# A change to a kernel

A Trainium2 kernel in Tile. Each change is traced through the code before it is run; then its result is given, and at the end why.

## The inputs

From the reference program:

~~~python
D_MODEL = 1024
BATCH = 1
SEQ = 1024
DEPTH = 2
DEC_BATCH = 1
DEC_SEQ = 512
PAST_LEN = 128
N_META = 16
HEAD_DIM = 64
BLOCK = 128
WINDOW = 128
ROPE_THETA = 10000.0
EPS = 1e-6
NEG_INF = -1e30
A_WIDTH = D_MODEL // 2
A_HEADS = A_WIDTH // HEAD_DIM
A_KV_HEADS = A_HEADS // 4
A_GROUP = A_HEADS // A_KV_HEADS
B_WIDTH = D_MODEL - A_WIDTH
B_VDIM = 2 * HEAD_DIM
B_HEADS = B_WIDTH // B_VDIM
MIX_WIDTH = A_WIDTH + B_WIDTH
A_Q = A_HEADS * HEAD_DIM
A_KV = A_KV_HEADS * HEAD_DIM
B_QK = 2 * B_HEADS * HEAD_DIM
IN_SIZES = (A_Q, A_KV, A_KV, A_WIDTH, B_QK, B_QK, B_WIDTH, B_WIDTH)
IN_WIDTH = A_Q + 2 * A_KV + A_WIDTH + 2 * B_QK + 2 * B_WIDTH
kernel_name = 'hymba_style_window_gqa_diff_attn_encoder'
_drawn_inputs = setup_inputs
def setup_inputs(seed: int = 0) -> dict:
    key = jax.random.key(seed)
    ks = jax.random.split(key, 14)
    f32 = jnp.float32
    return {
        'x_prompt': jax.random.normal(ks[0], (BATCH, SEQ, D_MODEL), f32),
        'x_sample': jax.random.normal(ks[1], (DEC_BATCH, DEC_SEQ, D_MODEL), f32),
        'meta_tokens': jax.random.normal(ks[2], (N_META, D_MODEL), f32),
        'w_in': jax.random.normal(ks[3], (DEPTH, D_MODEL, IN_WIDTH), f32) * D_MODEL ** -0.5,
        'w_out': jax.random.normal(ks[4], (DEPTH, MIX_WIDTH, D_MODEL), f32) * MIX_WIDTH ** -0.5,
        'pre_norm_g': 1.0 + 0.02 * jax.random.normal(ks[5], (DEPTH, D_MODEL), f32),
        'post_norm_g': 1.0 + 0.02 * jax.random.normal(ks[6], (DEPTH, D_MODEL), f32),
        'sink_logits': 0.5 * jax.random.normal(ks[7], (DEPTH, A_HEADS), f32),
        'lambda_q1': 0.1 * jax.random.normal(ks[8], (DEPTH, HEAD_DIM), f32),
        'lambda_k1': 0.1 * jax.random.normal(ks[9], (DEPTH, HEAD_DIM), f32),
        'lambda_q2': 0.1 * jax.random.normal(ks[10], (DEPTH, HEAD_DIM), f32),
        'lambda_k2': 0.1 * jax.random.normal(ks[11], (DEPTH, HEAD_DIM), f32),
        'subln_g': 1.0 + 0.02 * jax.random.normal(ks[12], (DEPTH, B_VDIM), f32),
    }
def setup_inputs(seed=0):
    import zlib
    import numpy as np
    out = dict(_drawn_inputs(seed))
    spreads = {}
    factors = {}
    for name, (base, spread) in spreads.items():
        noise = np.random.default_rng([zlib.crc32(name.encode()), seed]).standard_normal(out[name].shape)
        drawn = base * np.exp(spread * noise) if base else spread * noise
        out[name] = __import__('jax').numpy.asarray(drawn.astype(out[name].dtype))
    for name, factor in factors.items():
        out[name] = (out[name] * factor).astype(out[name].dtype)
    return out
~~~

## The kernel

This version passes the check below. Parts that the changes do not touch are left out, as marked.

~~~python
import heapq
import math
from contextlib import ExitStack
import numpy as np
import concourse.bass as bass
import concourse.tile as tile
from concourse import mybir
from concourse._compat import with_exitstack
from concourse.masks import make_identity
F32 = mybir.dt.float32
F32R = mybir.dt.float32r
AF = mybir.ActivationFunctionType
ALU = mybir.AluOpType
AX = mybir.AxisListType.X
PSUM = bass.MemoryType.PSUM
DRAM = bass.MemoryType.DRAM
D = 1024
META = 16
LP = 1040
LS = 528
T = LP + LS
EPS = 1e-6
NL = 2
LAMBDA_INIT = [0.8 - 0.6 * math.exp(-0.3 * l) for l in range(NL)]
CH = [(0, 392), (392, 392), (784, 392), (1176, 392)]
CN = 392
OCH = [
# ... lines 28 to 30 left out
SEQ = [(0, LP), (LP, LS)]
NE = 26
BOOST_W = 1000
BOOST_M = 1000
BOOST_E = 0
O0 = "b0123 s0 s1 f0 s2 p0 f1 n0 s3 p1 f2 n1 p2 f3 n2 p3 n3"
O1 = "b0123 s0 s1 f0 s2 p0 f1 s3 p1 f2 p2 f3 p3"
OUT_ORDER = (O0, O1)
RES = (1, 1)
FH = (1, 1)
UNITS = ((0, 1, 2, 3, 4, 5), (0, 1, 2, 3, 4, 5))
ONLY = 2
def even_tiles(t0, n, m):
    out = []
    o = 0
    while o < n:
        s = min(m, n - o)
        out.append((t0 + o, s))
        o += s
    return out
KT = [even_tiles(0, LP, 116), even_tiles(0, LS, 106)]
QG = [
    [
        [even_tiles(0, LP, 116)[a:b] for a, b in ((0, 2), (2, 4), (4, 6), (6, 9))],
        [even_tiles(0, LS, 106)[0:2], even_tiles(0, LS, 106)[2:5]],
    ],
    [
        [even_tiles(META, 1024, 128)[i:i + 2] for i in (0, 2, 4, 6)],
        [even_tiles(META, 512, 128)[0:2], even_tiles(META, 512, 128)[2:4]],
    ],
]
def column_order():
    order = []
    kinds = []
    def add(kind, cols):
        order.extend(cols)
        kinds.append(kind)
    def halves(bases, f):
        return [b + 32 * f + r for b in bases for r in range(32)]
    AQ, AK, AV, AG, BQ, BK, BV, BG = 0, 512, 640, 768, 1280, 1792, 2304, 2816
    add(("ak",), [AK + 64 * j + 32 * f + r for f in range(2) for j in range(2) for r in range(32)])
    add(("av",), [AV + i for i in range(128)])
    for g in range(2):
        heads = [AQ + 64 * (4 * g + i) for i in range(4)]
# ... lines 75 to 85 left out
COLS, KINDS = column_order()
ROWS = np.array(
# ... lines 88 to 90 left out
ENG = ("PE", "ACT", "DVE", "POOL", "SP")
def _size(pat, shape, kw):
    lhs, rhs = pat.split("->")
    def groups(t):
# ... lines 95 to 106 left out
    dims = dict(kw)
    for g, n in zip(groups(lhs), shape):
        known = 1
        free = None
# ... lines 111 to 124 left out
class Buf:
    def __init__(self, shape, dt, pool, ap=None, space="SB"):
        self.shape, self.dt, self.pool, self.ap, self.space = tuple(shape), dt, pool, ap, space
        self.acc = []
        self.left = 0
        self.stream = None
        self.live = pool is None
class View:
    def __init__(self, buf, shape, dt, chain, box, dims):
        self.buf, self.shape, self.dtype, self.chain, self.box, self.dims = buf, tuple(shape), dt, chain, box, dims
    def __getitem__(self, idx):
# ... lines 136 to 138 left out
        shape, box, dims = [], list(self.box), []
# ... lines 140 to 151 left out
        return View(self.buf, shape, self.dtype, self.chain + [("get", idx)], box,
                    None if self.dims is None else dims)
    def rearrange(self, pat, **kw):
        return View(self.buf, _size(pat, self.shape, kw), self.dtype,
                    self.chain + [("rearrange", pat, kw)], self.box, None)
    def bitcast(self, dt):
        return View(self.buf, self.shape, dt, self.chain + [("bitcast", dt)], self.box, self.dims)
    def to_broadcast(self, shape):
        return View(self.buf, shape, self.dtype, self.chain + [("to_broadcast", shape)], self.box, None)
    def partition_broadcast(self, n):
        return View(self.buf, (n,) + self.shape, self.dtype, self.chain + [("partition_broadcast", n)], self.box, None)
    def get(self):
        ap = self.buf.ap
        for c in self.chain:
            if c[0] == "get":
                ap = ap[c[1]]
            elif c[0] == "rearrange":
                ap = ap.rearrange(c[1], **c[2])
            else:
                ap = getattr(ap, c[0])(c[1])
        return ap
def view(buf):
    return View(buf, buf.shape, buf.dt, [], [(0, n) for n in buf.shape], list(range(len(buf.shape))))
def _real(x):
    return x.get() if isinstance(x, View) else x
class Op:
    pass
class Recorder:
    SYNC_TO = {"PE": 0.3, "ACT": 0.16, "DVE": 0.18, "POOL": 0.18, "SP": 0.15}
    SAME = {"PE": 0.0, "ACT": 0.143, "DVE": 0.127, "POOL": 0.102, "SP": 0.0}
    def __init__(self, nc):
        self.ops = []
        self.group = None
        self.stream = "dense"
        self.boost = 0
        self.extra = []
        self.last = None
        self.tensor = Engine(self, "PE", nc.tensor)
        self.vector = Engine(self, "DVE", nc.vector)
        self.scalar = Engine(self, "ACT", nc.scalar)
        self.gpsimd = Engine(self, "POOL", nc.gpsimd)
        self.sync = Engine(self, "SP", nc.sync)
    def call(self, forms, reads, writes, nbytes=0):
# ... lines 195 to 203 left out
        for eng, cost, one in forms:
# ... lines 205 to 212 left out
        return o
    def macro(self):
        rec = self
        class G:
            def __enter__(s):
                rec.group = Op()
                rec.group.alts = {}
            def __exit__(s, *a):
                rec.group = None
        return G()
    def any(self, *forms):
        got = [e.form(name, args, kw) for e, name, args, kw in forms]
        return self.call([g[0] for g in got], got[0][1], got[0][2])
    def any_tt(self, out, a, b, op):
        return self.any((self.vector, "tensor_tensor", (out, a, b), dict(op=op)),
                        (self.gpsimd, "tensor_tensor", (out, a, b), dict(op=op)))
    def any_copy(self, out, in_, scale=None):
        if scale is None:
            return self.any((self.scalar, "activation", (out, in_, AF.Copy), {}),
                            (self.vector, "tensor_copy", (out, in_), {}))
        return self.any((self.scalar, "activation", (out, in_, AF.Copy), dict(scale=scale)),
                        (self.vector, "tensor_scalar", (out, in_, scale, None), dict(op0=ALU.mult)))
# ... lines 235 to 249 left out
    def schedule(self):
# ... lines 251 to 257 left out
        free = {e: 0.0 for e in ENG}
# ... lines 259 to 265 left out
        def push(o):
            for e in o.alts:
                heapq.heappush(ready[e], (o.prio, o.seq, o))
# ... lines 269 to 354 left out
        if done != len(ops):
            raise RuntimeError(f"order stuck at {done} of {len(ops)}: " + str(
                {p.name: (cap.get(p), p.bufs, len(w)) for p, w in waiting.items()}))
        self.makespan = t
        return order
    def emit(self):
        for o in self.schedule():
            for b in o.new:
                b.ap = b.pool.tile(b.shape, b.dt)
            for fn, args, kw in o.calls:
                fn(*[_real(a) for a in args], **{k: _real(a) for k, a in kw.items()})
class Pool:
    def __init__(self, tp, name, bufs, space):
        self.tp, self.name, self.bufs, self.space = tp, name, bufs, space
        self.fifo = name not in ("ps_t", "ps_d", "sm", "rb", "ru", "rw", "st")
        self.queue = {}
    def tile(self, shape, dt):
        return self.tp.tile(list(shape), dt, tag=self.name, name=self.name)
class Engine:
    def __init__(self, rec, eng, raw):
        self.rec, self.eng, self.raw = rec, eng, raw
    def form(self, name, args, kw):
        fn = getattr(self.raw, name)
        outs = [kw["out"]] if "out" in kw else [args[0]]
        if kw.get("accum_out") is not None:
            outs.append(kw["accum_out"])
        reads = [v for v in list(args) + list(kw.values())
                 if isinstance(v, View) and not any(v is o for o in outs)]
        if name == "matmul" and not kw["start"]:
            reads.append(outs[0])
        n = 1
        for k in outs[0].shape[1:]:
            n *= k
        ps = any(isinstance(v, View) and v.buf.space == bass.MemoryType.PSUM for v in reads + outs)
        if name == "dma_start":
            cost = 0.0
        elif self.eng == "PE":
            if name == "transpose":
                cost = 0.109
            elif kw["lhsT"].dtype == F32R:
                cost = max(n / 2400 + 0.004, 0.109)
            else:
                cost = max(n / 600, 0.4)
        elif self.eng == "ACT":
            cost = (0.055 if ps else 0.095) + n * 0.000833 + (0.185 if "accum_out" in kw else 0.0)
            if isinstance(kw.get("scale"), View):
                cost += 0.055
        elif self.eng == "DVE":
            if name in ("tensor_reduce", "tensor_tensor_reduce"):
                src = kw["in_"] if "in_" in kw else kw["in0"]
                n = 1
                for k in src.shape[1:]:
                    n *= k
                cost = 0.066 + n * 0.001042 + (0.06 if name == "tensor_tensor_reduce" else 0.0)
            elif name == "reciprocal":
                cost = 0.064 + n * 0.0073
            elif name in ("tensor_copy", "tensor_scalar", "memset") and not ps:
                cost = 0.064 + n * 0.00052
            else:
                cost = 0.066 + n * 0.001042
                if name == "scalar_tensor_tensor" and isinstance(args[2], View):
                    cost += 0.06
        else:
            cost = 0.12 + n * (0.0022 if name == "tensor_tensor" else 0.0035)
            if kw.get("op") == ALU.pow:
                cost = 0.3 + 0.165 * n
        return (self.eng, cost, (fn, args, kw)), reads, [o for o in outs if isinstance(o, View)]
    def __getattr__(self, name):
        def go(*args, **kw):
            f, reads, writes = self.form(name, args, kw)
            nbytes = 0
            if name == "dma_start":
                nbytes = 4
                for k in kw["out"].shape:
                    nbytes *= k
            return self.rec.call([f], reads, writes, nbytes)
        return go
@with_exitstack
def hymba_kernel(ctx, tc, xT, w_in, w_out, rope, masks, pre_g, post_g, sub_g, sink_b, sink_m, lam_in, yT):
    real = tc.nc
    nc = Recorder(real)
    def maker(name, bufs, space=None):
        if space is None:
            tp = ctx.enter_context(tc.tile_pool(name=name, bufs=bufs))
        else:
            tp = ctx.enter_context(tc.tile_pool(name=name, bufs=bufs, space=space))
        p = Pool(tp, name, bufs, bass.MemoryType.PSUM if space == PSUM else "SB")
        def mk(shape, dt=F32):
            return view(Buf(shape, dt, p, None, p.space))
        return mk
    const_p = ctx.enter_context(tc.tile_pool(name="const", bufs=1))
    dr_p = ctx.enter_context(tc.tile_pool(name="dr", bufs=1, space=DRAM))
    class Fixed:
        def __init__(self, tp):
            self.tp = tp
        def tile(self, shape, dt, name):
            return view(Buf(shape, dt, None, self.tp.tile(list(shape), dt, name=name)))
    const, dr = Fixed(const_p), Fixed(dr_p)
# ... lines 453 to 459 left out
    k_p = maker("kk", 1)
# ... lines 461 to 463 left out
    at_p = maker("at", 2)
    og_p = maker("og", 2)
    sq_p = maker("sq", 2)
# ... lines 467 to 473 left out
    def dma(out, in_):
        if out.dtype == F32R:
            out = out.bitcast(F32)
        if in_.dtype == F32R:
            in_ = in_.bitcast(F32)
        nc.sync.dma_start(out=out, in_=in_)
    def f32(ap):
        return ap.bitcast(F32)
    def pair(dt=F32):
        return [slot([128, 4, CN], dt), slot([128, 4, CN], dt)]
    xin = {}
    def load_x(ci):
        t0, n = CH[ci]
        xin[ci] = pair()
        for k in range(0, 8, 2 if ci == 0 else 4):
            i, r = k // 4, slice(k, k + (2 if ci == 0 else 4))
            dma(xin[ci][i][:, r.start % 4:r.start % 4 + r.stop - r.start, 0:n], xT.rearrange("(a p) t -> p a t", p=128)[:, r, t0:t0 + n])
    preg = const.tile([128, NL, 8], F32, name="preg")
    dma(preg, pre_g)
    nc.boost = 100000
    load_x(0)
    nc.boost = 0
    for ci in range(1, 4):
        load_x(ci)
    ident = const.tile([128, 128], F32, name="ident")
    make_identity(real, ident.get())
    mhalf = const.tile([128, 4], F32, name="mhalf")
    nc.vector.memset(mhalf, -0.5)
    scl = const.tile([128, 1], F32, name="scl")
    nc.vector.memset(scl[0:64], -0.125)
    nc.vector.memset(scl[64:128], 1.0)
    cs = const.tile([128, 2, LP], F32, name="cs")
    dma(cs, rope)
    mk = const.tile([128, 576], F32, name="mk")
    dma(mk, masks)
    postg = const.tile([128, NL, 8], F32, name="postg")
    dma(postg, post_g)
    subg = const.tile([128, NL], F32, name="subg")
    dma(subg, sub_g)
    for l in range(NL):
        nc.vector.tensor_scalar(subg[:, l:l + 1], subg[:, l:l + 1], 0.5 * math.sqrt(128.0) * (1.0 - LAMBDA_INIT[l]), None, op0=ALU.mult)
    sinks = const.tile([128, NL * 8], F32, name="sinks")
    dma(sinks, sink_b.partition_broadcast(128))
    nsinks = const.tile([128, NL * 8], F32, name="nsinks")
    nc.vector.tensor_scalar(nsinks, sinks, -1.0, None, op0=ALU.mult)
    sinkm = const.tile([64, NL * 2], F32, name="sinkm")
    dma(sinkm, sink_m)
    nsinkm = const.tile([64, NL * 2], F32, name="nsinkm")
    nc.vector.tensor_scalar(nsinkm, sinkm, -1.0, None, op0=ALU.mult)
    lam = p_p([128, NL, 4, 64])
    dma(lam.rearrange("p l i d -> p (l i d)"), lam_in.partition_broadcast(128))
    lsc = p_p([128, 64])
    lsum = const.tile([128, NL, 2], F32, name="lsum")
    nlam = const.tile([128, NL], F32, name="nlam")
    for l in range(NL):
        for i in range(2):
            nc.vector.tensor_tensor(lsc, lam[:, l, 2 * i], lam[:, l, 2 * i + 1], op=ALU.mult)
            nc.vector.tensor_reduce(out=lsum[:, l, i:i + 1], in_=lsc, axis=AX, op=ALU.add)
    nc.scalar.activation(lsum, lsum, AF.Exp)
    for l in range(NL):
        nc.vector.tensor_tensor(nlam[:, l:l + 1], lsum[:, l, 1:2], lsum[:, l, 0:1], op=ALU.subtract)
        nc.vector.tensor_scalar(nlam[:, l:l + 1], nlam[:, l:l + 1], -LAMBDA_INIT[l], None, op0=ALU.add)
    X1 = dr.tile([128, 8, T], F32, name="X1")
    SC = []
    for l in range(NL):
        SC.append(dict(
            BS=[dr.tile([4, 128, T], F32R, name=f"BS{l}{h}") for h in range(4)],
            AQ=[dr.tile([4, 128, T], F32R, name=f"AQ{l}{g}") for g in range(2)],
            AK=dr.tile([2, 128, T], F32R, name=f"AK{l}"),
            AV=dr.tile([2, T, 128], F32R, name=f"AV{l}"),
            BV=[dr.tile([T, 256], F32R, name=f"BV{l}{h}") for h in range(4)],
            GT=dr.tile([8, 128, T], F32, name=f"GT{l}"),
            MX=dr.tile([8, 128, T], F32R, name=f"MX{l}"),
        ))
    def pieces(n):
        m = n // 4 if n % 128 else 128
        return even_tiles(0, n, m)
    def rstd_bc(acc, n, scale):
        ps_ = pieces(n)
        pt = ps_t([128, 512])
# ... lines 554 to 575 left out
    after = []
    def rows(tiles, k):
        return [t[:, j] for t in tiles for j in range(k)]
    def prestats(xs, tmp, n, only=False):
        tt = (lambda o, a, b, op: nc.vector.tensor_tensor(o, a, b, op=op)) if only else nc.any_tt
        for i in range(2):
            for j in range(0, 4, 2 if only else 4):
                r = slice(j, j + (2 if only else 4))
                nc.scalar.activation(tmp[i][:, r, 0:n], xs[i][:, r, 0:n], AF.Square)
        tt(tmp[0][:, :, 0:n], tmp[0][:, :, 0:n], tmp[1][:, :, 0:n], ALU.add)
        for k in (2, 1):
            tt(tmp[0][:, 0:k, 0:n], tmp[0][:, 0:k, 0:n], tmp[0][:, k:2 * k, 0:n], ALU.add)
        return rstd_bc(tmp[0][:, 0, 0:n], n, 1.0 / D)
    def prenorm(l, ci, xs, rb, n):
# ... lines 590 to 604 left out
        hT[ci] = (rows(his, 4), rows(los, 4))
    def load_w(src, pool=None):
        nc.boost = BOOST_W
        nc.extra = [after[0]] if pool and after else []
        raw = wraw_p([128, 1024])
        dma(raw, src)
        w = (pool or whl_p)([128, 2, 8, 128], F32R)
        rv = raw.rearrange("p (a c) -> p a c", a=8)
        nc.any_copy(w[:, 0], rv)
        nc.any_tt(w[:, 1], rv, f32(w[:, 0]), ALU.subtract)
        nc.extra = []
        nc.boost = 0
        return w
    def dense(ws, hi, lo, n):
        ps = ps_d([128, 512])
        k = len(hi)
        for a in range(k):
            with nc.macro():
                for i, (wt, ht) in enumerate(((0, hi), (0, lo), (1, hi))):
                    nc.tensor.matmul(
                        ps[:, 0:n], lhsT=ws[a][:, wt], rhs=ht[a][:, 0:n],
                        start=(a == 0 and i == 0), stop=(a == k - 1 and i == 2))
        return ps
    def wrows(w, r0=0, k=8):
        return [w[:, :, a] for a in range(r0, r0 + k)]
    def rope_parts(t0, n):
        out = []
        for b0, L in SEQ:
            lo, hi = max(t0, b0), min(t0 + n, b0 + L)
            if lo < hi:
                out.append((slice(lo - t0, hi - t0), slice(lo - b0, hi - b0)))
        return out
    t1s = {}
    def inproj(l, e, pool=None):
        kind = KINDS[e]
        S = SC[l]
        w = wrows(load_w(w_in[l, e], pool))
        for ci, (t0, n) in enumerate(CH):
# ... lines 643 to 669 left out
            elif k == "ak":
# ... lines 671 to 681 left out
                for f in range(2):
                    for j in range(2):
                        r = 64 * f + 32 * j
                        dma(S["AK"][j].rearrange("(l f r) t -> f r l t", l=2, f=2)[f][:, :, t0:t0 + n],
                            st[r:r + 32, 0:2, 0:n])
            elif k in ("av", "bv"):
                m = n // 4
                vt = ru_p([128, 2, CN])
                nc.any_copy(vt[:, 0, 0:n], ps[:, 0:n])
                pt = ps_t([128, 512])
                with nc.macro():
                    for j in range(4):
                        nc.tensor.transpose(pt[0:m, 128 * j:128 * j + 128], vt[:, 0, m * j:m * j + m], ident)
                st = st_p([128, 4, 2, 128], F32R)
                if k == "bv":
                    pin = pt[0:m].rearrange("p (j e) -> p j e", j=4)
                    nc.any_copy(st[0:m, :, 0], pin)
                    nc.vector.tensor_tensor(st[0:m, :, 1], pin, f32(st[0:m, :, 0]), op=ALU.subtract)
                    dma(S["BV"][kind[1]][t0:t0 + n].rearrange("(j p) e -> p j e", j=4),
                        st[0:m].rearrange("p j l e -> p j (l e)"))
                else:
                    for g in range(2):
                        pin = pt[0:m].rearrange("p (j e) -> p j e", j=4)[:, :, 64 * g:64 * g + 64]
                        nc.scalar.activation(st[0:m, :, g, 0:64], pin, AF.Copy)
                        nc.vector.tensor_tensor(
                            st[0:m, :, g, 64:128], pin, f32(st[0:m, :, g, 0:64]), op=ALU.subtract)
                        dma(S["AV"][g, t0:t0 + n].rearrange("(j p) e -> p j e", j=4), st[0:m, :, g])
            else:
                th = ru_p([128, 2, CN])
                nc.scalar.activation(th[:, 0, 0:n], ps[:, 0:n], AF.Tanh, scale=0.5)
                nc.vector.scalar_tensor_tensor(
                    th[:, 1, 0:n], th[:, 0, 0:n], 1.0, ps[:, 0:n], op0=ALU.add, op1=ALU.mult)
                dma(S["GT"][kind[1]][:, t0:t0 + n], th[:, 1, 0:n])
            nc.boost = 0
    def attn_b(l, h):
        S = SC[l]
        for s in range(2):
            b0, L = SEQ[s]
            kts = KT[s]
            nk = len(kts)
            kt = k_p([128, 2, LP], F32R)
            dma(kt[:, :, 0:L], S["BS"][h][2:4, :, b0:b0 + L].rearrange("x p t -> p x t"))
            vt = v_p([128, 9, 256], F32R)
            m = kts[0][1]
            dma(vt[0:m, 0:nk - 1], S["BV"][h][b0:b0 + m * (nk - 1)].rearrange("(j p) e -> p j e", p=m))
            ml = kts[-1][1]
            dma(vt[0:ml, nk - 1], S["BV"][h][b0 + m * (nk - 1):b0 + L])
            for grp in QG[l][s]:
                ng = len(grp)
                g0 = grp[0][0]
                N = sum(x[1] for x in grp)
                M0 = grp[0][1]
                qts = []
                for j in range(0, ng, 2):
                    q0 = grp[j][0]
                    nq = sum(x[1] for x in grp[j:j + 2])
                    qt = q_p([128, 2, 2, 256], F32R)
                    dma(qt[:, 0, :, 0:nq], S["BS"][h][0:2, :, b0 + q0:b0 + q0 + nq].rearrange("x p t -> p x t"))
                    dma(qt[0:64, 1, :, 0:nq], qt[64:128, 0, :, 0:nq])
                    dma(qt[64:128, 1, :, 0:nq], qt[0:64, 0, :, 0:nq])
                    qts.append(qt)
                l0 = sm_p([128, 4])
                aa = []
                for qi, (q0, M) in enumerate(grp):
                    qt = qts[qi // 2]
                    o = (qi % 2) * M0
                    l1 = sm_p([128, 4])
                    pp = []
                    for c in range(2):
                        sp = ps_s([128, 1536])
                        f = 248
                        pieces = [(0, 264), (264, 512), (776, 264)] if s == 0 else [(0, 264), (264, 264)]
                        with nc.macro():
                            for (k0, kn) in pieces:
                                for v in range(2):
                                    nc.tensor.matmul(
                                        sp[0:M, f + k0:f + k0 + kn], lhsT=qt[:, v, c, o:o + M],
                                        rhs=kt[:, c, k0:k0 + kn], start=(v == 0), stop=(v == 1))
                        nc.vector.tensor_reduce(out=l1[0:M, 2 + c:3 + c], in_=sp[0:M, f:f + L], axis=AX, op=ALU.min)
                        p = p_p([128, LP])
                        acc = l0[0:M, qi:qi + 1] if c == 0 else l1[0:M, 0:1]
                        nc.scalar.activation(
                            p[0:M, 0:L], sp[0:M, f:f + L], AF.Exp, bias=l1[0:M, 2 + c:3 + c], scale=-1.0,
                            accum_out=acc)
                        pp.append(p)
                    nc.vector.reciprocal(l1[0:M, 1:2], l1[0:M, 0:1])
                    nc.vector.scalar_tensor_tensor(
                        l1[0:M, 1:2], l1[0:M, 1:2], nlam[0:M, l:l + 1], l0[0:M, qi:qi + 1],
                        op0=ALU.mult, op1=ALU.mult)
                    nc.vector.scalar_tensor_tensor(
                        pp[0][0:M, 0:L], pp[1][0:M, 0:L], l1[0:M, 1:2], pp[0][0:M, 0:L],
                        op0=ALU.mult, op1=ALU.add)
                    aa.append(pp[0])
                po = ps_o([128, 512])
                for ki, (k0, kn) in enumerate(kts):
                    pt = ps_t([128, 512])
                    with nc.macro():
                        for qi, (q0, M) in enumerate(grp):
                            o = q0 - g0
                            nc.tensor.transpose(pt[0:kn, o:o + M], aa[qi][0:M, k0:k0 + kn], ident[0:M, 0:M])
                    at = at_p([128, 2, 512], F32R)
                    nc.any_copy(at[0:kn, 0, 0:N], pt[0:kn, 0:N])
                    nc.vector.tensor_tensor(
                        at[0:kn, 1, 0:N], pt[0:kn, 0:N], f32(at[0:kn, 0, 0:N]), op=ALU.subtract)
                    with nc.macro():
                        for i, (vi, ai) in enumerate(((0, 0), (128, 0), (0, 1))):
                            nc.tensor.matmul(
                                po[:, 0:N], lhsT=vt[0:kn, ki, vi:vi + 128], rhs=at[0:kn, ai, 0:N],
                                start=(ki == 0 and i == 0), stop=(ki == nk - 1 and i == 2))
                sq = sq_p([128, 352])
                nc.scalar.activation(sq[:, 0:N], po[:, 0:N], AF.Square)
                gl = gl_p([128, 352])
                dma(gl[:, 0:N], S["GT"][4 + h][:, b0 + g0:b0 + g0 + N])
                og = og_p([128, 352])
                nc.vector.scalar_tensor_tensor(
                    og[:, 0:N], po[:, 0:N], subg[:, l:l + 1], gl[:, 0:N], op0=ALU.mult, op1=ALU.mult)
                pt = ps_t([128, 512])
                with nc.macro():
                    for qi, (q0, M) in enumerate(grp):
                        nc.tensor.transpose(
                            pt[0:M, 128 * qi:128 * qi + 128], sq[:, q0 - g0:q0 - g0 + M], ident)
                col = sm_p([128, 4])
                full = sum(1 for x in grp if x[1] == M0)
                parts = [(0, full, M0)]
                if full < ng:
                    parts.append((full, ng, grp[-1][1]))
                for (ja, jb, M) in parts:
                    cj, lj = col[0:M, ja:jb], l0[0:M, ja:jb]
                    nc.vector.tensor_reduce(
                        out=cj, in_=pt[0:M, 128 * ja:128 * jb].rearrange("p (j e) -> p j e", e=128),
                        axis=AX, op=ALU.add)
                    nc.gpsimd.tensor_tensor(lj, lj, lj, op=ALU.mult)
                    nc.gpsimd.tensor_scalar(lj, lj, 128.0 * EPS, None, op0=ALU.mult)
                    nc.gpsimd.tensor_tensor(cj, cj, lj, op=ALU.add)
                    nc.gpsimd.tensor_tensor(cj, cj, mhalf[0:M, ja:jb], op=ALU.pow)
                pb = ps_t([128, 512])
                with nc.macro():
                    for qi, (q0, M) in enumerate(grp):
                        nc.tensor.transpose(
                            pb[:, q0 - g0:q0 - g0 + M], col[0:M, qi:qi + 1].to_broadcast([M, 128]), ident[0:M, 0:M])
                nc.vector.tensor_tensor(og[:, 0:N], og[:, 0:N], pb[:, 0:N], op=ALU.mult)
                dma(S["MX"][4 + h][:, b0 + g0:b0 + g0 + N], og[:, 0:N])
    def attn_a(l, g):
        S = SC[l]
        AK, AV, AQ = S["AK"][g], S["AV"][g], S["AQ"][g]
        for s in range(2):
            b0, L = SEQ[s]
            nb = (L - META) // 128
            kt = k_p([128, 8, 144], F32R)
            dma(kt[:, 0, 0:META], AK[:, b0:b0 + META])
            dma(kt[:, 0:nb, META:144], AK[:, b0 + META:b0 + L].rearrange("p (j t) -> p j t", t=128))
            nc.vector.tensor_copy(
                kt[:, 1:nb, 0:META], f32(kt[:, 0:1, 0:META]).to_broadcast([128, nb - 1, META]))
            kf = kt.rearrange("p j t -> p (j t)")
            vt = v_p([128, 9, 128], F32R)
            dma(vt[:, 0:nb, :], AV[b0 + META:b0 + L].rearrange("(j p) e -> p j e", p=128))
            dma(vt[0:META, 8, :], AV[b0:b0 + META])
            units = []
            for b in range(-1 if l == 0 else 0, nb):
                u = dict(b=b)
                if b < 0:
                    u.update(M=64, nq=16, q0=b0, k0=0, NK=144, nh=1, mask=mk[0:64, 432:576],
                             kts=[(0, 16, 8), (16, 128, 0)],
                             sk=sinkm[:, 2 * l + g:2 * l + g + 1], nsk=nsinkm[:, 2 * l + g:2 * l + g + 1])
                else:
                    lo, hi = max(b - 1, 0), min(b + 2, nb)
                    off = 144 if b == 0 else 0
                    mo = 144 * (b - lo)
                    u.update(M=128, nq=128, q0=b0 + META + 128 * b, k0=144 * lo, NK=144 * (hi - lo), nh=4,
                             mask=mk[:, off:off + 144 * (hi - lo)],
                             kts=[(mo, 16, 8)] + [(144 * (j - lo) + 16, 128, j) for j in range(lo, hi)],
                             sk=sinks[:, 8 * l + 4 * g:8 * l + 4 * g + 4],
                             nsk=nsinks[:, 8 * l + 4 * g:8 * l + 4 * g + 4])
                units.append(u)
            heads = [(u, i) for u in units for i in range(u["nh"])]
            for c0 in range(0, len(heads), 3):
                sp = ps_s([128, 3, 512])
                batch = heads[c0:c0 + 3]
                for bi, (u, i) in enumerate(batch):
                    M, NK, nq, q0 = u["M"], u["NK"], u["nq"], u["q0"]
                    if i == 0:
                        qt = q_p([128, 2, 4, nq], F32R)
                        dma(qt[:, 0], AQ[:, :, q0:q0 + nq].rearrange("x p t -> p x t"))
                        dma(qt[0:64, 1], qt[64:128, 0])
                        dma(qt[64:128, 1], qt[0:64, 0])
# ... lines 867 to 869 left out
                        u["ls"] = sm_p([128, 4, 1])
                    with nc.macro():
                      for v in range(2):
                        nc.tensor.matmul(
                            sp[0:M, bi, 0:NK], lhsT=u["q"][:, v, M * i:M * i + M], rhs=kf[:, u["k0"]:u["k0"] + NK],
                            start=(v == 0), stop=(v == 1))
                nc.extra = [nc.last]
                for bi, (u, i) in enumerate(batch):
                    M, NK = u["M"], u["NK"]
                    if i % 2 == 0:
                        u["pt"] = p_p([128, 2, 432])
                    pi = u["pt"][0:M, i % 2, 0:NK]
                    nm, ls = u["nm"], u["ls"]
                    nc.vector.tensor_tensor_reduce(
                        out=pi, in0=sp[0:M, bi, 0:NK], in1=u["mask"], scale=1.0, scalar=u["nsk"][0:M, i:i + 1],
                        op0=ALU.add, op1=ALU.min, accum_out=nm[0:M, i:i + 1])
                    nc.scalar.activation(
# ... lines 887 to 889 left out
                for (u, i) in batch:
                    if i == u["nh"] - 1:
                        attn_a_tail(S, g, u, vt)
    def attn_a_tail(S, g, u, vt):
        M, nh, nq, q0, kts = u["M"], u["nh"], u["nq"], u["q0"], u["kts"]
        nk = len(kts)
        nmv, lsv = u["nm"][0:M, 0:nh], u["ls"][0:M, 0:nh, 0]
        nc.vector.tensor_tensor(nmv, nmv, u["sk"], op=ALU.add)
        nc.scalar.activation(nmv, nmv, AF.Exp)
        nc.vector.tensor_tensor(lsv, lsv, nmv, op=ALU.add)
        nc.vector.reciprocal(lsv, lsv)
        N = 4 * nq
        h2 = N // 2
        po = ps_o([128, 512])
        for ki, (k0, kn, vi) in enumerate(kts):
            pt = ps_t([128, 512])
            with nc.macro():
                for i in range(nh):
                    nc.tensor.transpose(pt[0:kn, M * i:M * i + M], u["p"][i][:, k0:k0 + kn], ident[0:M, 0:M])
            at = at_p([128, 2, 512], F32R)
            nc.any_copy(at[0:kn, 0, 0:N], pt[0:kn, 0:N])
            nc.vector.tensor_tensor(
                at[0:kn, 1, 0:N], pt[0:kn, 0:N], f32(at[0:kn, 0, 0:N]), op=ALU.subtract)
            with nc.macro():
                for v in range(2):
                    nc.tensor.matmul(
                        po[:, 0:N], lhsT=vt[0:kn, vi, :], rhs=at[0:kn, v, 0:N],
                        start=(ki == 0 and v == 0), stop=(ki == nk - 1 and v == 1))
        gl = gl_p([128, 2, 128])
        glv = gl[:, :, 0:nq]
        dma(glv, S["GT"][2 * g:2 * g + 2, :, q0:q0 + nq].rearrange("x p t -> p x t"))
        og = og_p([128, 352])
        ogv = og[:, 0:h2]
        nc.scalar.activation(og[0:64, 0:h2], po[64:128, 0:h2], AF.Copy, scale=0.5)
        nc.scalar.activation(og[64:128, 0:h2], po[0:64, h2:N], AF.Copy, scale=0.5)
        nc.vector.scalar_tensor_tensor(
            og[0:64, 0:h2], po[0:64, 0:h2], 0.5, og[0:64, 0:h2], op0=ALU.mult, op1=ALU.add)
        nc.vector.scalar_tensor_tensor(
            og[64:128, 0:h2], po[64:128, h2:N], 0.5, og[64:128, 0:h2], op0=ALU.mult, op1=ALU.add)
        pb = ps_t([128, 512])
        if nh == 4:
            rl = sq_p([128, 2, 2, 64])
            for j in range(2):
                nc.any_copy(rl[:, j], u["ls"][:, j:4:2].to_broadcast([128, 2, 64]))
            with nc.macro():
                for j in range(2):
                    nc.tensor.transpose(
# ... lines 937 to 944 left out
        dma(S["MX"][2 * g:2 * g + 2, :, q0:q0 + nq].rearrange("x p t -> p x t"), og3)
    def load_mix(l, ci, half, small=False):
        nc.boost = BOOST_M
        his, los = [], []
# ... lines 949 to 964 left out
    def outproj(l):
        part, mix, accs, kept = {}, {}, {}, {}
        src = xT.rearrange("(a p) t -> p a t", p=128) if l == 0 else X1
# ... lines 968 to 981 left out
        def squares(ci, d, od, n):
            acc = accs[ci][0]
            if d == 0:
                nc.scalar.activation(acc[:, 0:n], od, AF.Square)
            else:
                sq = t1_p([128, CN])
                nc.scalar.activation(sq[:, 0:n], od, AF.Square)
                nc.any_tt(acc[:, 0:n], acc[:, 0:n], sq[:, 0:n], ALU.add)
        def second(*cs_):
# ... lines 991 to 993 left out
            for dp in range(4):
# ... lines 995 to 1000 left out
                for ci in cs_:
                    hi, lo, n = mix[ci]
                    for d in (2 * dp, 2 * dp + 1):
# ... lines 1004 to 1008 left out
                        squares(ci, d, od, n)
        def full(*cs_):
            for ci in cs_:
                hb, lb, n = load_mix(l, ci, FH[l])
                ha, la, n = load_mix(l, ci, 1 - FH[l], ci == 3)
                mix[ci] = ha + hb, la + lb, n
                part[ci] = pair()
                accs[ci] = t1_p([128, CN]), n
            for dp in range(4):
                wa = load_w(w_out[l, 1 - FH[l], dp], k_p if dp % 2 else None)
                wb = load_w(w_out[l, FH[l], dp], v_p if dp % 2 else None)
                for ci in cs_:
                    hi, lo, n = mix[ci]
                    for d in (2 * dp, 2 * dp + 1):
                        r0 = 4 * (d % 2)
                        ps = dense(wrows(wa, r0, 4) + wrows(wb, r0, 4), hi, lo, n)
                        od = part[ci][d // 4][:, d % 4, 0:n]
                        nc.boost = BOOST_E
                        nc.any_copy(od, ps[:, 0:n])
                        nc.boost = 0
                        squares(ci, d, od, n)
        xin, rbs = {}, {}
        def fetch(ci):
            xin[ci] = pair()
            for u in range(2):
                o = 0
                for (t0, m) in OCH[l][ci]:
                    dma(xin[ci][u][:, :, o:o + m], src[:, 4 * u:4 * u + 4, t0:t0 + m])
                    o += m
# ... lines 1038 to 1055 left out
        def pre(ci):
            if l < NL - 1:
                prenorm(l + 1, ci, xin[ci], rbs[ci], accs[ci][1])
# ... lines 1059 to 1066 left out
    for l in range(NL):
        order = [units[u] for u in UNITS[l]]
        for e, pool in zip(order[0][0], (None, None, k_p, v_p, None, None)):
            inproj(l, e, pool)
        for u in range(6):
# ... lines 1072 to 1078 left out
        outproj(l)
    with tc.manual_schedule():
        nc.emit()
def _consts():
    pos = np.arange(LP, dtype=np.float32)
    inv = (np.float32(1.0) / (np.float32(10000.0) ** (np.arange(0, 64, 2, dtype=np.float32) / np.float32(64.0)))).astype(np.float32)
    ang = (pos[:, None] * inv[None, :]).astype(np.float32)
    c, s = np.cos(ang).astype(np.float32), np.sin(ang).astype(np.float32)
    rope = np.stack([np.tile(c.T, (4, 1)), np.tile(s.T, (4, 1))], axis=1)
    p = np.arange(128)[:, None]
    cc = np.arange(384)[None, :]
    big = np.float32(1e30)
    band = np.where((cc >= p) & (cc <= p + 256), np.float32(0), big)
    z = np.zeros((128, META), np.float32)
    x = np.full((128, META), big, np.float32)
    m = np.full((128, 144), 0, np.float32)
    j = np.arange(144)[None, :]
    mi = (np.arange(64) % 16)[:, None]
    m[0:64] = np.where((j < META) | (j - mi <= 128), np.float32(0), big)
    masks = np.concatenate([x, band[:, 0:128], z, band[:, 128:256], x, band[:, 256:384], m], axis=1).astype(np.float32)
    return np.ascontiguousarray(rope.astype(np.float32)), np.ascontiguousarray(masks)
def kernel(**inputs):
    import concourse.bacc as _bacc
    from concourse.bass_utils import run_bass_kernel_spmd as _run
    a = {k: np.asarray(v) for k, v in inputs.items()}
    meta = a["meta_tokens"].T
    x = np.concatenate([meta, a["x_prompt"][0].T, meta, a["x_sample"][0].T], axis=1)
    win = a["w_in"][:, :, COLS].reshape(NL, 8, 128, NE, 128).transpose(0, 3, 2, 1, 4).reshape(NL, NE, 128, 1024)
    wout = a["w_out"][:, ROWS, :].reshape(NL, 2, 4, 128, 4, 2, 128).transpose(0, 1, 4, 3, 5, 2, 6).reshape(NL, 2, 4, 128, 1024)
    rope, masks = _consts()
    arrs = dict(
        x=x, w_in=win, w_out=wout, rope=rope, masks=masks,
        pre_g=a["pre_norm_g"].reshape(NL, 8, 128).transpose(2, 0, 1),
        post_g=a["post_norm_g"].reshape(NL, 8, 128).transpose(2, 0, 1),
        sub_g=a["subln_g"].T,
        sink_b=a["sink_logits"].reshape(-1),
        sink_m=np.repeat(a["sink_logits"].reshape(NL, 2, 4), META, axis=2).transpose(2, 0, 1).reshape(64, NL * 2),
        lam=np.stack([a["lambda_q1"], a["lambda_k1"], a["lambda_q2"], a["lambda_k2"]], axis=1).reshape(-1),
    )
    nc = _bacc.Bacc("TRN2", target_bir_lowering=False, num_devices=1)
    arrays, args = {}, []
    for name, v in arrs.items():
        v = np.ascontiguousarray(v)
        arrays[f"in_{name}_dram"] = v
        args.append(nc.dram_tensor(f"in_{name}_dram", v.shape, mybir.dt.from_np(v.dtype), kind="ExternalInput").ap())
    args.append(nc.dram_tensor("out_0_dram", (D, T), F32, kind="ExternalOutput").ap())
    with tile.TileContext(nc) as tc:
        hymba_kernel(tc, *args)
    r = _run(nc, [arrays], core_ids=[0])
    y = r.results[0]["out_0_dram"]
    yp = np.ascontiguousarray(y[:, META:LP].T)[None]
    ys = np.ascontiguousarray(y[:, LP + META:].T)[None]
    return yp, ys
~~~

## The check

Each version is built for the chip and then run in the instruction-level simulator with its race detector on. The run must end, and the outputs must be finite and agree with the reference within bounds. A version can fail by a data race, a semaphore race, a deadlock, NaN or inf, wrong values, a read of memory that it has not written, or a refusal by the build. The simulator fills memory that was never written with NaN and refuses most reads of bytes that still belong to an earlier tile. Tile gives a tile its slot at its first write; tiles of one tag take their slots in the order in which the code first writes them, while other ready work may be reordered; a deadlock over slots is found when the kernel is built.

## Change 1, to the kernel above

~~~diff
--- before.py
+++ after.py
@@ -48,7 +48,6 @@
         out.append((t0 + o, s))
         o += s
     return out
-KT = [even_tiles(0, LP, 116), even_tiles(0, LS, 106)]
 QG = [
     [
         [even_tiles(0, LP, 116)[a:b] for a, b in ((0, 2), (2, 4), (4, 6), (6, 9))],
@@ -389,10 +388,14 @@
         if name == "dma_start":
             cost = 0.0
         elif self.eng == "PE":
+            src = args[1] if name == "transpose" else kw["lhsT"]
+            m = 1
+            for k in src.shape[1:]:
+                m *= k
             if name == "transpose":
-                cost = 0.109
-            elif kw["lhsT"].dtype == F32R:
-                cost = max(n / 2400 + 0.004, 0.109)
+                cost = max(m / 1200, n / 2400) + 0.002
+            elif src.dtype == F32R:
+                cost = max(n / 2400 + 0.004, m / 1200 + 0.002)
             else:
                 cost = max(n / 600, 0.4)
         elif self.eng == "ACT":
@@ -502,9 +505,15 @@
     scl = const.tile([128, 1], F32, name="scl")
     nc.vector.memset(scl[0:64], -0.125)
     nc.vector.memset(scl[64:128], 1.0)
+    sgn = const.tile([64, 4], F32, name="sgn")
+    for c, k in ((0, 16), (2, 32)):
+        nc.vector.memset(sgn[0:2 * k, c:c + 1], -1.0)
+        nc.vector.memset(sgn[0:k, c:c + 1], 1.0)
+        nc.vector.memset(sgn[0:2 * k, c + 1:c + 2], 1.0)
+        nc.vector.memset(sgn[0:k, c + 1:c + 2], 0.0)
     cs = const.tile([128, 2, LP], F32, name="cs")
     dma(cs, rope)
-    mk = const.tile([128, 576], F32, name="mk")
+    mk = const.tile([128, 560], F32, name="mk")
     dma(mk, masks)
     postg = const.tile([128, NL, 8], F32, name="postg")
     dma(postg, post_g)
@@ -713,19 +722,29 @@
                     th[:, 1, 0:n], th[:, 0, 0:n], 1.0, ps[:, 0:n], op0=ALU.add, op1=ALU.mult)
                 dma(S["GT"][kind[1]][:, t0:t0 + n], th[:, 1, 0:n])
             nc.boost = 0
+    def stacked(out, p, M, k):
+        p = p.rearrange("q (o e) -> q o e", o=1).to_broadcast([M, k, 16])
+        out = out.rearrange("q (o e) -> q o e", o=k)
+        nc.any((nc.gpsimd, "tensor_copy", (out, p), {}), (nc.vector, "tensor_copy", (out, p), {}),
+               (nc.scalar, "activation", (out, p, AF.Copy), {}))
+    def split_rows(pt, k, N, which):
+        at = at_p([128, 2, 512], F32R)
+        a, x = at[0:k, 0, 0:N], at[0:k, 1, 0:N]
+        nc.any_copy(a, pt[0:k, 0:N], sgn[0:k, 2 * which:2 * which + 1])
+        nc.vector.scalar_tensor_tensor(
+            x, pt[0:k, 0:N], sgn[0:k, 2 * which + 1:2 * which + 2], f32(a), op0=ALU.mult, op1=ALU.add)
+        return x
     def attn_b(l, h):
         S = SC[l]
         for s in range(2):
             b0, L = SEQ[s]
-            kts = KT[s]
-            nk = len(kts)
+            nk = L // 128
             kt = k_p([128, 2, LP], F32R)
             dma(kt[:, :, 0:L], S["BS"][h][2:4, :, b0:b0 + L].rearrange("x p t -> p x t"))
             vt = v_p([128, 9, 256], F32R)
-            m = kts[0][1]
-            dma(vt[0:m, 0:nk - 1], S["BV"][h][b0:b0 + m * (nk - 1)].rearrange("(j p) e -> p j e", p=m))
-            ml = kts[-1][1]
-            dma(vt[0:ml, nk - 1], S["BV"][h][b0 + m * (nk - 1):b0 + L])
+            dma(vt[:, 0:nk], S["BV"][h][b0:b0 + 128 * nk].rearrange("(j p) e -> p j e", p=128))
+            for r in range(4):
+                dma(vt[16 * r:16 * r + 16, nk, 0:128], S["BV"][h][b0 + 128 * nk:b0 + L, 128 * (r % 2):128 * (r % 2) + 128])
             for grp in QG[l][s]:
                 ng = len(grp)
                 g0 = grp[0][0]
@@ -773,21 +792,33 @@
                         op0=ALU.mult, op1=ALU.add)
                     aa.append(pp[0])
                 po = ps_o([128, 512])
-                for ki, (k0, kn) in enumerate(kts):
+                for ki in range(nk + 1):
+                    k0 = 128 * ki
                     pt = ps_t([128, 512])
+                    if ki == nk:
+                        pm = sq_p([128, 352])
+                        for qi, (q0, M) in enumerate(grp):
+                            stacked(pm[0:M, 64 * qi:64 * qi + 64], aa[qi][0:M, k0:k0 + 16], M, 4)
                     with nc.macro():
                         for qi, (q0, M) in enumerate(grp):
                             o = q0 - g0
-                            nc.tensor.transpose(pt[0:kn, o:o + M], aa[qi][0:M, k0:k0 + kn], ident[0:M, 0:M])
+                            if ki < nk:
+                                nc.tensor.transpose(pt[:, o:o + M], aa[qi][0:M, k0:k0 + 128], ident[0:M, 0:M])
+                            else:
+                                nc.tensor.transpose(
+                                    pt[0:64, o:o + M], pm[0:M, 64 * qi:64 * qi + 64], ident[0:M, 0:M])
+                    if ki == nk:
+                        x = split_rows(pt, 64, N, 1)
+                        nc.tensor.matmul(po[:, 0:N], lhsT=vt[0:64, nk, 0:128], rhs=x, start=False, stop=True)
+                        continue
                     at = at_p([128, 2, 512], F32R)
-                    nc.any_copy(at[0:kn, 0, 0:N], pt[0:kn, 0:N])
-                    nc.vector.tensor_tensor(
-                        at[0:kn, 1, 0:N], pt[0:kn, 0:N], f32(at[0:kn, 0, 0:N]), op=ALU.subtract)
+                    nc.any_copy(at[:, 0, 0:N], pt[:, 0:N])
+                    nc.vector.tensor_tensor(at[:, 1, 0:N], pt[:, 0:N], f32(at[:, 0, 0:N]), op=ALU.subtract)
                     with nc.macro():
                         for i, (vi, ai) in enumerate(((0, 0), (128, 0), (0, 1))):
                             nc.tensor.matmul(
-                                po[:, 0:N], lhsT=vt[0:kn, ki, vi:vi + 128], rhs=at[0:kn, ai, 0:N],
-                                start=(ki == 0 and i == 0), stop=(ki == nk - 1 and i == 2))
+                                po[:, 0:N], lhsT=vt[:, ki, vi:vi + 128], rhs=at[:, ai, 0:N],
+                                start=(ki == 0 and i == 0), stop=False)
                 sq = sq_p([128, 352])
                 nc.scalar.activation(sq[:, 0:N], po[:, 0:N], AF.Square)
                 gl = gl_p([128, 352])
@@ -827,29 +858,32 @@
         for s in range(2):
             b0, L = SEQ[s]
             nb = (L - META) // 128
-            kt = k_p([128, 8, 144], F32R)
+            kt = k_p([128, 4, 272], F32R)
             dma(kt[:, 0, 0:META], AK[:, b0:b0 + META])
-            dma(kt[:, 0:nb, META:144], AK[:, b0 + META:b0 + L].rearrange("p (j t) -> p j t", t=128))
+            dma(kt[:, 0:nb // 2, META:272], AK[:, b0 + META:b0 + L].rearrange("p (j t) -> p j t", t=256))
             nc.vector.tensor_copy(
-                kt[:, 1:nb, 0:META], f32(kt[:, 0:1, 0:META]).to_broadcast([128, nb - 1, META]))
+                kt[:, 1:nb // 2, 0:META], f32(kt[:, 0:1, 0:META]).to_broadcast([128, nb // 2 - 1, META]))
             kf = kt.rearrange("p j t -> p (j t)")
             vt = v_p([128, 9, 128], F32R)
             dma(vt[:, 0:nb, :], AV[b0 + META:b0 + L].rearrange("(j p) e -> p j e", p=128))
-            dma(vt[0:META, 8, :], AV[b0:b0 + META])
+            for r in range(2):
+                dma(vt[16 * r:16 * r + 16, 8, :], AV[b0:b0 + META])
             units = []
             for b in range(-1 if l == 0 else 0, nb):
                 u = dict(b=b)
                 if b < 0:
-                    u.update(M=64, nq=16, q0=b0, k0=0, NK=144, nh=1, mask=mk[0:64, 432:576],
+                    u.update(M=64, nq=16, q0=b0, k0=0, NK=144, nh=1, mask=mk[0:64, 416:560],
                              kts=[(0, 16, 8), (16, 128, 0)],
                              sk=sinkm[:, 2 * l + g:2 * l + g + 1], nsk=nsinkm[:, 2 * l + g:2 * l + g + 1])
                 else:
                     lo, hi = max(b - 1, 0), min(b + 2, nb)
-                    off = 144 if b == 0 else 0
-                    mo = 144 * (b - lo)
-                    u.update(M=128, nq=128, q0=b0 + META + 128 * b, k0=144 * lo, NK=144 * (hi - lo), nh=4,
-                             mask=mk[:, off:off + 144 * (hi - lo)],
-                             kts=[(mo, 16, 8)] + [(144 * (j - lo) + 16, 128, j) for j in range(lo, hi)],
+                    at = [16 + 272 * (j // 2) + 128 * (j % 2) for j in range(lo, hi)]
+                    k0 = at[0] - (16 if lo % 2 == 0 and hi - lo == 2 else 0)
+                    off = 144 if b == 0 else 0 if b == nb - 1 else 16
+                    mo = 272 * (lo // 2 + hi - lo - 2) - k0
+                    u.update(M=128, nq=128, q0=b0 + META + 128 * b, k0=k0, NK=16 + 128 * (hi - lo), nh=4,
+                             mask=mk[:, off:off + 16 + 128 * (hi - lo)],
+                             kts=[(at[j - lo] - k0, 128, j) for j in range(lo, hi)] + [(mo, 0, 8)],
                              sk=sinks[:, 8 * l + 4 * g:8 * l + 4 * g + 4],
                              nsk=nsinks[:, 8 * l + 4 * g:8 * l + 4 * g + 4])
                 units.append(u)
@@ -903,6 +937,16 @@
         po = ps_o([128, 512])
         for ki, (k0, kn, vi) in enumerate(kts):
             pt = ps_t([128, 512])
+            if kn == 0:
+                pm = sq_p([128, 352])
+                for i in range(nh):
+                    stacked(pm[:, 32 * i:32 * i + 32], u["p"][i][:, k0:k0 + 16], M, 2)
+                with nc.macro():
+                    for i in range(nh):
+                        nc.tensor.transpose(pt[0:32, M * i:M * i + M], pm[:, 32 * i:32 * i + 32], ident)
+                x = split_rows(pt, 32, N, 0)
+                nc.tensor.matmul(po[:, 0:N], lhsT=vt[0:32, vi, :], rhs=x, start=False, stop=True)
+                continue
             with nc.macro():
                 for i in range(nh):
                     nc.tensor.transpose(pt[0:kn, M * i:M * i + M], u["p"][i][:, k0:k0 + kn], ident[0:M, 0:M])
@@ -1090,12 +1134,11 @@
     big = np.float32(1e30)
     band = np.where((cc >= p) & (cc <= p + 256), np.float32(0), big)
     z = np.zeros((128, META), np.float32)
-    x = np.full((128, META), big, np.float32)
     m = np.full((128, 144), 0, np.float32)
     j = np.arange(144)[None, :]
     mi = (np.arange(64) % 16)[:, None]
     m[0:64] = np.where((j < META) | (j - mi <= 128), np.float32(0), big)
-    masks = np.concatenate([x, band[:, 0:128], z, band[:, 128:256], x, band[:, 256:384], m], axis=1).astype(np.float32)
+    masks = np.concatenate([z, band[:, 0:128], z, band[:, 128:384], m], axis=1).astype(np.float32)
     return np.ascontiguousarray(rope.astype(np.float32)), np.ascontiguousarray(masks)
 def kernel(**inputs):
     import concourse.bacc as _bacc
~~~

### Trace

1. The diff, hunk by hunk.
 - `KT` is deleted.
 - `form` gains `src` and `m`, and the PE costs change.
 - `sgn` [64,4] is a new constant; `mk` and `masks` go from 576 to 560 columns.
 - `stacked` and `split_rows` are new helpers using tags sq (through `pm`) and at.
 - `attn_b`: key tiles become `nk` of 128 plus one of 16. `vt` slot `nk` holds four 16-row copies, and the last matmul of `po` has K=64.
 - `attn_a`: `kt` becomes [128,4,272], `vt` slot 8 gets two copies, and `k0`, `NK`, `mask`, `kts` are new.
 - `attn_a_tail`: a branch for `kn == 0`.
 - `_consts`: the mask layout.

2. `KT` and the cost model. The printed uses of `KT` were `kts = KT[s]` in `attn_b`, now gone, and `QG` calls `even_tiles` itself. In `form`, `args[1]` of a printed transpose is a View. `col[...].to_broadcast([M, 128])` has a list shape, so `src.shape[1:]` works. Matmuls pass `lhsT` by keyword. Costs steer the order; dependencies do not come from them.

3. `sgn`. For (0,16): column 0 is -1 on rows 0:32, then 1 on 0:16; column 1 is 1 on 0:32, then 0 on 0:16. For (2,32) the same holds over 64 rows. All memsets start at partition 0 and run on DVE; the recorder sees the overlapping boxes, since `Fixed.tile` returns a tracked view. Every row that is read is written: `sgn[0:k, ...]` has k=32 with `which`=0 and k=64 with `which`=1.

4. `split_rows` arithmetic. `a` is sgn·pt rounded to float32r. Then `x` = pt·{0 or 1} + a. Upper half: 0·pt + hi = hi, with pt finite. Lower half: pt − hi = lo. Operands: pt is the only PSUM tensor input of `scalar_tensor_tensor`; the [k,1] scalar and `f32(a)` are in SBUF starting at partition 0, so the Trainium skill's VectorE rules on one PSUM tensor input and on equal start quadrants are met. `any_copy` with a View scale gives ACT a per-partition scale, an operand the skill allows for an ACTIVATE, or DVE a [P,1] scalar. `form` lists both Views as reads.

5. `stacked`. For `attn_a`, `p` is [128,16], viewed as [128,1,16] and broadcast to [128,2,16]; `out` is [128,32] viewed as [128,2,16]. The three alternatives touch SBUF only, so POOL is legal. The box of each slice is kept by `rearrange`. `pm` uses 4·32=128 columns in `attn_a` and at most 3·64=192 in `attn_b`, within 352.

6. `attn_b` coverage. s=0: `nk = 1040 // 128` = 8, tiles 0..1023, tail 1024..1039. s=1: 528//128 = 4, tail 512..527. `vt` has 9 slots, so index 8 is in bounds. The four DMAs fill rows 0:16 with V-hi, 16:32 V-lo, 32:48 V-hi, 48:64 V-lo, columns 0:128. These are exactly the rows of `vt[0:64, nk, 0:128]`. The transposed `pm` gives p four times; after `split_rows` the rows are hi, hi, lo, lo. The sum is hi·Vhi + hi·Vlo + lo·Vhi + lo·Vlo, the old three terms plus a tiny one.

7. `attn_b` accumulation. First trip ki=0, i=0 has start=True. Middle trips have both flags off. The last one, ki=nk, has `start=False, stop=True`. `form` appends `po` to the reads when start is false, so the chain stays ordered behind the first matmul. The transposes write `pt[0:64, o:o+M]` for all grp members and `split_rows` reads `pt[0:64, 0:N]`: nothing unwritten. For ki<nk, all 128 rows are written.

8. `attn_a` keys. Each pair occupies 272 columns: meta 0:16, even block 16:144, odd block 144:272. With nb=8 the DMA fills four pairs (`t=256`); the copy fills meta for pairs 1..3. With nb=4, two pairs, 544 columns.
 - b=0: lo=0, hi=2, k0=0, NK=272, mo=0, keys at 16 and 144.
 - b=1: lo=0, hi=3, k0=16, NK=400, blocks at 0, 128, 272, mo=272−16=256.
 - b=2: lo=1, k0=144, blocks at 0, 144, 272, mo=128.
 - b=6: lo=5, k0=688, end 1088, mo=816−688=128.
 - b=7: lo=6, hi=8, k0=816, NK=272, mo=0.
 - s=1, b=3: k0=272, end 544, mo=0.
 All lie inside written columns, and NK ≤ 400 fits a 512-column bank and the 432 columns of `u["pt"]`.

9. Does the mask fit both orders? `mk` is z 0:16, band[0:128] 16:144, z 144:160, band[128:384] 160:416, m 416:560. For b=2, off=16 gives band-left, z, middle, right: keys are block1, meta, block2, block3, a match. For b=1 the keys are block0, block1, meta, block2, while the mask puts z before the middle: a suspected mismatch. But the middle band has cc 128..255, and `(cc >= p) & (cc <= p + 256)` holds for every p in 0..127, so columns 128:272 are all zero either way. The right band starts at 272 in both. The ends: off=144 gives z, middle, right for b=0; off=0 gives z, left, z plus part of the middle, zeros, for b=nb−1. Widths agree with NK. The meta unit uses 416:560, which is m.

10. `attn_a_tail`. For b≥0 the meta entry comes last, so the tile loop never sets stop and the branch's matmul does. In that case `nk-1` is the meta entry. For b=-1 `kts` has no kn=0, so the old stop applies, and its first entry reads `vt[0:16, 8]`, which is written. In the branch `vt[0:32, 8]` carries V[hi|lo] twice; `x` is hi rows then lo rows, so `po` collects both terms in the same column halves that the following ACT copies fold together.

11. Could tags deadlock? sq and at are fifo, and ps_t is not. `pm` is freed once its transposes end; `sq` or `rl` follows it in code order, and the next `pm` waits for its turn and for one of the two slots. So following code order always makes progress. One risk remains: a later transpose taking ps_t slots while the meta `pt` waits for `pm`, its own `at` queued behind the meta `at`. The `pm` copies need only p, the same input as the earlier transposes. The bodies of `schedule` and `call` and the ps_t count are left out, so this stays possible, not shown.

12. Space: `sgn` adds 32 bytes a partition, `mk` gives back 64, and `kt` at 4352 bytes is under the other `k_p` tile of 8320.

13. Weighing: no certain fault turned up. The riskiest new access is the K=64 matmul on `vt[0:64, nk, 0:128]`, closed by `for r in range(4):` with its DMA of 16 rows each. The mask order is closed by the all-zero middle band. What remains is a stuck order in the unseen scheduler. The forecast is a pass.

Verdict before the run: it passes the check (chance of passing: 83 in 100).

### Result

The version passed the check.

## Why change 1 passed

A near version was refused by the build:

~~~text
AssertionError: matmul: the stationary operand (lhsT) lowers to [[1040, 116], [0, 4], [1, 16]], which must be a [K, M] pattern with exactly one free dimension (got 3 dims including the partition dim); slice or rearrange lhsT so its free dims merge (the compiler back end: "RHS AP can only have one free dimension")
  line 1160, in kernel: hymba_kernel(tc, *args)
  line 1116, in hymba_kernel: nc.emit()
  line 364, in emit: fn(*[_real(a) for a in args], **{k: _real(a) for k, a in kw.items()})
~~~

From that version to this one:

~~~diff
--- before.py
+++ after.py
@@ -723,6 +723,9 @@
                 dma(S["GT"][kind[1]][:, t0:t0 + n], th[:, 1, 0:n])
             nc.boost = 0
-    def stacked(p, M, k):
-        return p.rearrange("q (o e) -> q o e", o=1).to_broadcast([M, k, 16])
+    def stacked(out, p, M, k):
+        p = p.rearrange("q (o e) -> q o e", o=1).to_broadcast([M, k, 16])
+        out = out.rearrange("q (o e) -> q o e", o=k)
+        nc.any((nc.gpsimd, "tensor_copy", (out, p), {}), (nc.vector, "tensor_copy", (out, p), {}),
+               (nc.scalar, "activation", (out, p, AF.Copy), {}))
     def split_rows(pt, k, N, which):
         at = at_p([128, 2, 512], F32R)
@@ -793,4 +796,8 @@
                     k0 = 128 * ki
                     pt = ps_t([128, 512])
+                    if ki == nk:
+                        pm = sq_p([128, 352])
+                        for qi, (q0, M) in enumerate(grp):
+                            stacked(pm[0:M, 64 * qi:64 * qi + 64], aa[qi][0:M, k0:k0 + 16], M, 4)
                     with nc.macro():
                         for qi, (q0, M) in enumerate(grp):
@@ -800,5 +807,5 @@
                             else:
                                 nc.tensor.transpose(
-                                    pt[0:64, o:o + M], stacked(aa[qi][0:M, k0:k0 + 16], M, 4), ident[0:M, 0:M])
+                                    pt[0:64, o:o + M], pm[0:M, 64 * qi:64 * qi + 64], ident[0:M, 0:M])
                     if ki == nk:
                         x = split_rows(pt, 64, N, 1)
@@ -874,5 +881,5 @@
                     k0 = at[0] - (16 if lo % 2 == 0 and hi - lo == 2 else 0)
                     off = 144 if b == 0 else 0 if b == nb - 1 else 16
-                    mo = 272 * ((lo + 1) // 2) - k0
+                    mo = 272 * (lo // 2 + hi - lo - 2) - k0
                     u.update(M=128, nq=128, q0=b0 + META + 128 * b, k0=k0, NK=16 + 128 * (hi - lo), nh=4,
                              mask=mk[:, off:off + 16 + 128 * (hi - lo)],
@@ -932,8 +939,10 @@
             pt = ps_t([128, 512])
             if kn == 0:
+                pm = sq_p([128, 352])
+                for i in range(nh):
+                    stacked(pm[:, 32 * i:32 * i + 32], u["p"][i][:, k0:k0 + 16], M, 2)
                 with nc.macro():
                     for i in range(nh):
-                        nc.tensor.transpose(
-                            pt[0:32, M * i:M * i + M], stacked(u["p"][i][:, k0:k0 + 16], M, 2), ident[0:M, 0:M])
+                        nc.tensor.transpose(pt[0:32, M * i:M * i + M], pm[:, 32 * i:32 * i + 32], ident)
                 x = split_rows(pt, 32, N, 0)
                 nc.tensor.matmul(po[:, 0:N], lhsT=vt[0:32, vi, :], rhs=x, start=False, stop=True)
~~~

The change was most exposed at its new 16-key tail. `stacked` has to repeat 16 columns of p so that one transpose yields 64 rows (32 in `attn_a_tail`), and a transpose takes that data as the stationary operand. The rule, stated by the message, is that `lhsT` must be a [K, M] pattern with exactly one free dimension.

The near version passed the repeated view straight to the transpose. The message's `[[1040, 116], [0, 4], [1, 16]]` is that view: p's row of LP = 1040, M = 116, k = 4, 16 columns. A step of 0 cannot merge with a step of 1, so the build refused it, in `attn_b`. The `attn_a_tail` call has the same form with k = 2.

Here `stacked(out, p, M, k)` copies into `pm`, and the transposes read `pm[0:M, 64 * qi:64 * qi + 64]` and `pm[:, 32 * i:32 * i + 32]`, contiguous with one free dimension.

The near version held a second fault, not run: `272 * ((lo + 1) // 2) - k0` gives 0 − 16 = −16 at b=1 and 272 − 288 = −16 at b=3 of the long sequence. `272 * (lo // 2 + hi - lo - 2) - k0` gives 256 at both.

On a chip. No chip run of this version is shown, and a pass in the simulator leaves that open.

The trace in hindsight. The forecast was right. Steps 8 and 9 decided most: recounting offsets, masks and ends confirms them. Step 5 checked `stacked` for engine and width but never asked about the stationary pattern, the risk that the near version met.

Step 2 is false in "has a list shape": `View` stores `tuple(shape)`. Step 11 is false in "need only p": the copies write `pm`, so they also need one of the two sq slots (`maker("sq", 2)`), and an earlier `sq` holder is released only after transposes into a ps_t tile.

Step 11's deadlock doubt rested on the left-out `schedule` and `call`; the pass settles it for this build. The row, sign and accumulation counts of steps 3, 4, 6, 7 and 10 recount correctly. Step 10 is false only in "column halves that the following ACT copies fold together": the hi and lo columns of `vt` become the partition halves `po[0:64]` and `po[64:128]`, and the `scalar_tensor_tensor` calls after the ACT copies add them.

To carry over. When a transpose or matmul is given a broadcast or repeated view as its stationary operand, write out the lowered pattern and check that it has one free dimension. When key columns are regrouped, evaluate the offset formula for even and odd block numbers and both ends.
